# A change to a kernel

A Trainium2 kernel in Tile for eight cores. Each change is traced through the code before it is run; then its result is given, and at the end why.

## The inputs

From the reference program:

~~~python
D_MODEL = 2048
BATCH = 1
SEQ = 512
DEPTH = 1
CHUNK = 64
N_MEM = 256
RMS_EPS = 1e-5
NEG_INF = -1e30
A_HEAD_DIM = 64
A_WIDTH = D_MODEL // 4
A_HEADS = A_WIDTH // A_HEAD_DIM
A_PREV_CHUNKS = 8
A_MAX_REL = 128
B_HEAD_DIM = 64
B_WIDTH = D_MODEL // 2
B_HEADS = B_WIDTH // B_HEAD_DIM
B_LORA_W = 64
B_LORA_A = 64
B_LORA_V = 32
B_LORA_G = 160
B_GN_EPS = 64e-5
C_HEAD_DIM = 64
C_WIDTH = D_MODEL // 4
C_HEADS = C_WIDTH // C_HEAD_DIM
C_KV_HEADS = 2
C_KV_WIDTH = C_KV_HEADS * C_HEAD_DIM
C_WINDOW = 128
C_PREV_CHUNKS = C_WINDOW // CHUNK - 1
T5_BUCKETS = 32
T5_MAX_DIST = 128
MIX_WIDTH = A_WIDTH + B_WIDTH + C_WIDTH
X_HEADS = 4
X_HEAD_DIM = 128
X_WIDTH = X_HEADS * X_HEAD_DIM
D_FF = 4 * D_MODEL
B_SHIFT_SIZES = (B_WIDTH, B_WIDTH, B_WIDTH, B_LORA_W, B_LORA_A, B_LORA_G)
B_SHIFT_WIDTH = sum(B_SHIFT_SIZES)
B_SHIFT_SPLITS = [int(i) for i in np.cumsum(B_SHIFT_SIZES)[:-1]]
B_OFF = 3 * A_WIDTH
C_OFF = B_OFF + B_SHIFT_WIDTH
~~~

The reference program's inputs, by name, type and shape, before any split over the cores:

~~~text
x: bfloat16 [1, 512, 2048]
mem: bfloat16 [1, 256, 2048]
norm_mix: bfloat16 [1, 2048]
w_in: bfloat16 [1, 2048, 5664]
w_vres_down: bfloat16 [0, 2048, 32]
w_out: bfloat16 [1, 2048, 2048]
a_rel_bias: bfloat16 [1, 257, 8]
rwkv_mu: bfloat16 [1, 3360]
rwkv_mu_vres: bfloat16 [0, 32]
rwkv_w0: bfloat16 [1, 1024]
rwkv_w_up: bfloat16 [1, 64, 1024]
rwkv_a0: bfloat16 [1, 1024]
rwkv_a_up: bfloat16 [1, 64, 1024]
rwkv_v0: bfloat16 [0, 1024]
rwkv_v_up: bfloat16 [0, 32, 1024]
rwkv_g_up: bfloat16 [1, 160, 1024]
rwkv_k_k: bfloat16 [1, 1024]
rwkv_k_a: bfloat16 [1, 1024]
rwkv_r_k: bfloat16 [1, 16, 64]
rwkv_ln_w: bfloat16 [1, 1024]
rwkv_ln_b: bfloat16 [1, 1024]
c_sinks: bfloat16 [1, 8]
t5_bias: bfloat16 [32, 8]
norm_x: bfloat16 [1, 2048]
norm_mem: bfloat16 [1, 2048]
x_wq: bfloat16 [1, 2048, 512]
x_wk: bfloat16 [1, 2048, 512]
x_wv: bfloat16 [1, 2048, 512]
x_wo: bfloat16 [1, 512, 2048]
norm_mlp: bfloat16 [1, 2048]
mlp_w1: bfloat16 [1, 2048, 8192]
mlp_w2: bfloat16 [1, 8192, 2048]
norm_final: bfloat16 [2048]
~~~

## The kernel

This version passes the check below. Parts that the changes do not touch are left out, as marked.

~~~python
import math
import numpy as np
import concourse.bass as bass
import concourse.tile as tile
from concourse import mybir
from concourse.kernels.custom_comms.mesh import tile_mesh_allgather_device, tile_mesh_alltoall_device
BF = mybir.dt.bfloat16
F32 = mybir.dt.float32
F16 = mybir.dt.float16
FR = mybir.dt.float32r
OP = mybir.AluOpType
AF = mybir.ActivationFunctionType
AX = mybir.AxisListType
ALL8 = ("core_a", "core_b", "hbm")
GROUPS = [list(range(8))]
# ... lines 16 to 36 left out
def _consts():
# ... lines 38 to 63 left out
    out = {"eye": f16.pop("eye")}
# ... lines 65 to 67 left out
def kernel(tc, ins, outs):
    nc = tc.nc
    V, S, T, G = nc.vector, nc.scalar, nc.tensor, nc.gpsimd
    import ml_dtypes
    from contextlib import ExitStack
    es = ExitStack()
    es.enter_context(nc.allow_low_precision(reason="operands are rounded to the matmul dtype"))
# ... lines 75 to 80 left out
    big = es.enter_context(tc.tile_pool(name="big", bufs=1))
    cp = es.enter_context(tc.tile_pool(name="cp", bufs=1))
    wk_ = es.enter_context(tc.tile_pool(name="work", bufs=1))
    pp = es.enter_context(tc.tile_pool(name="psum", bufs=8, space=bass.MemoryType.PSUM))
    def psum(shape=(128, 512), dt=F32):
        return pp.tile(list(shape), dt, name="ps", tag="ps", bufs=5)
    def psua(shape=(128, 512), dt=F32):
        return pp.tile(list(shape), dt, name="pa", tag="pa", bufs=3)
    def v4(ap):
        return ap.rearrange("p (t c) -> p t c", t=4)
    def v8(ap):
        return ap.rearrange("p (c t) -> p c t", c=8)
    def fw(name, dt=F32, shape=(128, 512)):
        return wk_.tile(list(shape), dt, name=name, tag="f", bufs=16)
    def hw(name, shape=(128, 4, 128), dt=FR):
        return wk_.tile(list(shape), dt, name=name, tag="f", bufs=16)
    def k4(name, shape, dt=F32):
        return wk_.tile(list(shape), dt, name=name, tag="k4", bufs=2)
    order = ExitStack()
    order.enter_context(tc.manual_schedule())
# ... lines 101 to 108 left out
    S.dma_start(out=grow[:], in_=ins["norm_mix"][0].rearrange("(k p) -> k p", p=128))
    xt = big.tile([128, 4, 2048], BF, name="xt", tag="g16a")
# ... lines 111 to 120 left out
    for q, n in enumerate(vecs):
        G.dma_start(out=rows[q:q + 1, :], in_=ins[n][:, :])
    G.dma_start(out=rows[4:5, :], in_=ins["rwkv_r_k"][:, :, :].rearrange("a h d -> a (h d)"))
    for q, n in enumerate(("norm_x", "norm_mem", "norm_mlp")):
# ... lines 125 to 128 left out
    win = big.tile([128, 16, 1056], BF, name="win", tag="g33a")
    wv = ins["w_in"][0].rearrange("(k p) c -> p k c", p=128)
    for q in range(2):
        ks = slice(8 * q, 8 * q + 8)
        nc.sync.dma_start(out=win[:, ks, 0:288], in_=wv[:, ks, 4608:4896])
    wup = cp.tile([128, 128], BF, name="wup")
    gup = cp.tile([128, 2, 128], BF, name="gup")
    S.dma_start(out=wup[0:64, :], in_=ins["rwkv_w_up"][0])
    S.dma_start(out=wup[64:128, :], in_=ins["rwkv_a_up"][0])
    S.dma_start(out=gup[:, 0], in_=ins["rwkv_g_up"][0, 0:128])
    S.dma_start(out=gup[0:32, 1], in_=ins["rwkv_g_up"][0, 128:160])
    for i in (1, 0, 2):
        nc.sync.dma_start(out=win[:, :, 288 + 128 * i:416 + 128 * i], in_=wv[:, :, bass.ds(pid * 128 + 1536 + 1024 * i, 128)])
    arow = wk_.tile([1, 1024], BF, name="arow", tag="f", bufs=16)
# ... lines 143 to 147 left out
    G.dma_start(out=sink[:], in_=ins["c_sinks"][0:1, 0:1].broadcast_to((128, 1)))
    def C16(n):
        return cb[:, o16[n][0]:o16[n][0] + o16[n][1]]
    eyeb = C16("eye")
    cst = cp.tile([128, 8], F32, name="cst")
    for q, v in enumerate([1e-5, 64e-5, 10 * math.log(2.0), 1.0]):
        G.memset(cst[:, q:q + 1], v)
    EPS, GEPS, KB, ONE = (cst[:, q:q + 1] for q in range(4))
# ... lines 156 to 158 left out
    G.tensor_copy(out=eyeh[:], in_=eyeb)
    eyef = cp.tile([128, 128], F32, name="eyef")
    G.tensor_copy(out=eyef[:], in_=eyeb)
    vpid = V.partition_id()
    junk = wk_.tile([128, 2048], BF, name="junk", tag="kvall")
    junkd = wk_.tile([128, 2048], BF, name="junkd", tag="hT")
    ss = cp.tile([128, 8], F32, name="ss")
    rs = cp.tile([128, 8], F32, name="rs")
    psg = psum((128, 16), BF)
    T.transpose(psg[:], grow[:], eyeb[0:16, 0:16])
    gmix = cp.tile([128, 16], F32, name="gmix")
    V.tensor_copy(out=gmix[:], in_=psg[:])
    for t in range(4):
        if t % 2:
            S.activation(out=junk[:], in_=xt[:, t], func=AF.Square, accum_out=ss[:, t:t + 1])
        else:
            V.scalar_tensor_tensor(out=junkd[:], in0=xt[:, t], scalar=1.0, in1=xt[:, t], op0=OP.mult, op1=OP.mult, accum_out=ss[:, t:t + 1])
    S.activation(out=rs[:, 0:4], in_=ss[:, 0:4], func=AF.Ln, scale=1.0 / 2048, bias=EPS)
    S.activation(out=rs[:, 0:4], in_=rs[:, 0:4], func=AF.Exp, scale=-0.5)
    xTp = big.tile([128, 16, 514], F16, name="xTp", tag="g16b")
# ... lines 179 to 183 left out
    dg = fw("dg", F32, (128, 4, 128))
    for k in range(16):
        pt = psum((128, 512), BF)
        for t in range(4):
            T.transpose(pt[:, 128 * t:128 * t + 128], xt[:, t, 128 * k:128 * k + 128], eyeb)
        if k in (4, 7, 10, 13):
            S.activation(out=xT[:, k], in_=pt[:], func=AF.Copy, scale=gmix[:, k:k + 1])
        else:
            V.tensor_scalar(out=xT[:, k], in0=pt[:], scalar1=gmix[:, k:k + 1], scalar2=None, op0=OP.mult)
# ... lines 193 to 195 left out
    prb = psum()
    T.matmul(prb[:], onesf[:], dg[:].rearrange("p t c -> p (t c)"), start=True, stop=True)
    S.activation(out=rb, in_=prb[:], func=AF.Copy)
    psr = psum((128, 16), BF)
    T.transpose(psr[:], rows[:, :], eyeb[0:16, 0:16])
    pv = cp.tile([128, 16], F32, name="pv")
    V.tensor_copy(out=pv[:], in_=psr[:])
# ... lines 203 to 205 left out
    V.tensor_scalar(out=po[:], in0=pv[:], scalar1=-1.0, scalar2=1.0, op0=OP.mult, op1=OP.add)
    OMU = [po[:, 5 + q:6 + q] for q in range(6)]
    OKA = po[:, 3:4]
    xown = wk_.tile([128, 16, 65], F16, name="xown", tag="hT")
    V.tensor_copy(out=xown[:], in_=xTp[:, :, bass.ds(vpid * 64 + 1, 65)])
    rbo = cp.tile([128, 65], F32, name="rbo")
    V.tensor_copy(out=rbo[:], in_=rbp[:, bass.ds(vpid * 64 + 1, 65)])
    pl0 = psum()
# ... lines 214 to 224 left out
    for i, m in ((0, 128), (1, 128), (2, 32)):
        V.tensor_tensor(out=lp[0:m, i], in0=pl0[0:m, 65 * i:65 * i + 65], in1=rbo[0:m, :], op=OP.mult)
        V.tensor_scalar(out=lt[0:m, i], in0=lp[0:m, i, 0:64], scalar1=MU[3 + i][0:m, :], scalar2=None, op0=OP.mult)
        V.scalar_tensor_tensor(out=lt[0:m, i], in0=lp[0:m, i, 1:65], scalar=OMU[3 + i][0:m, :], in1=lt[0:m, i], op0=OP.mult, op1=OP.add)
    V.tensor_scalar(out=le[:, 0], in0=lt[:, 0], scalar1=two[:], scalar2=-30.0, op0=OP.mult, op1=OP.max)
    V.tensor_scalar(out=le[:, 1:3], in0=lt[:, 1:3], scalar1=-30.0, scalar2=None, op0=OP.max)
    S.activation(out=le[:], in_=le[:], func=AF.Exp, scale=-1.0)
    S.activation(out=le[:], in_=le[:], func=AF.Ln, bias=ONE)
    S.activation(out=le[:], in_=le[:], func=AF.Exp, scale=-1.0)
    V.tensor_copy(out=lg[64:128, 0], in_=lt[64:128, 0])
    V.tensor_scalar(out=lg[0:64, 0], in0=le[0:64, 0], scalar1=2.0, scalar2=-1.0, op0=OP.mult, op1=OP.add)
    V.tensor_copy(out=lg[:, 1:3], in_=le[:, 1:3])
    V.tensor_copy(out=cb[0:1, 128:129], in_=lg[0:1, 1, 0:1])
    nc.sync.dma_start(out=cb[:, 128:n16], in_=d16[:, 128:n16])
    V.tensor_copy(out=win[0:1, 0, 672:673], in_=lg[0:1, 1, 0:1])
# ... lines 240 to 243 left out
    lga = wk_.tile([128, 8, 3, 64], F16, name="lga", tag="kvall")
    tile_mesh_allgather_device(tc, lga[:].rearrange("p r a t -> p r (a t)"), lg[:].rearrange("p a t -> p (a t)"), "R p f -> S p R f", replica_groups=GROUPS)
# ... lines 246 to 252 left out
    def inproj(c0, m):
        ps = psum()
# ... lines 255 to 257 left out
    def shifted(ps, qi, name):
        P = fw("P")
        V.tensor_tensor(out=P[:], in0=ps[:], in1=rb, op=OP.mult)
        o = fw(name)
        S.activation(out=o[:], in_=P[:], func=AF.Copy, scale=OMU[qi])
        V.scalar_tensor_tensor(out=o[:, 1:512], in0=P[:, 0:511], scalar=MU[qi], in1=o[:, 1:512], op0=OP.mult, op1=OP.add)
        return o
    def rc(n, parts=128):
        t = cp.tile([128, o16[n][1]], FR, name="r_" + n)
# ... lines 267 to 270 left out
    pw = psum()
    T.matmul(v8(pw[:]), wup[0:64, :], lga[0:64, :, 0], start=True, stop=True)
    pa = psum()
    T.matmul(v8(pa[:]), wup[64:128, :], lga[64:128, :, 0], start=True, stop=True)
    blkr, cenr, eyer = rc("blk"), rc("cen", 64), rc("eye")
    onesr = rc("ones")
    sq = fw("sq", FR)
    S.activation(out=sq[:], in_=b_k[:], func=AF.Square, scale=KK)
    ld, av = fw("ld"), fw("av")
    for o, p, b in ((ld, pw, W0), (av, pa, A0)):
        V.tensor_scalar(out=o[:], in0=p[:], scalar1=b, scalar2=-60.0, op0=OP.add, op1=OP.max)
        S.activation(out=o[:], in_=o[:], func=AF.Exp, scale=-1.0)
        S.activation(out=o[:], in_=o[:], func=AF.Ln, bias=ONE)
        S.activation(out=o[:], in_=o[:], func=AF.Exp, scale=-1.0)
    gi = fw("gi")
    V.tensor_tensor_scan(out=gi[:], data0=C16("scan"), data1=ld[:], initial=0.0, op0=OP.mult, op1=OP.add)
    ge = fw("ge")
    V.tensor_tensor(out=ge[:], in0=gi[:], in1=ld[:], op=OP.subtract)
    DC = math.exp(-0.5)
    e1, e2, e3 = fw("e1"), fw("e2"), fw("e3")
    S.activation(out=e1[:], in_=ge[:], func=AF.Exp, scale=-DC)
    S.activation(out=e2[:], in_=gi[:], func=AF.Exp, scale=DC)
    S.activation(out=e3[:], in_=gi[:], func=AF.Exp, scale=-DC)
    pvv0 = inproj(544, 128)
    pk = psum()
    T.matmul(pk[:], blkr[:], sq[:], start=True, stop=True)
    pg = psum()
    T.matmul(v8(pg[:]), gup[:, 0], lga[:, :, 1], start=True, stop=False)
    last_pe = T.matmul(v8(pg[:]), gup[0:32, 1], lga[0:32, :, 2], start=False, stop=True)
    gate = wk_.tile([128, 512], F32, name="gate")
    last_act = S.activation(out=gate[:], in_=pg[:], func=AF.Copy)
    V.tensor_copy(out=arow[0:1, 257:640], in_=arow[0:1, 256:257].broadcast_to((1, 383)))
    p5 = psum()
    T.matmul(p5[0:1, 0:384], t5c[:, :], C16("oh"), start=True, stop=True)
    V.tensor_copy(out=arow[0:1, 640:1024], in_=p5[0:1, 0:384])
# ... lines 306 to 310 left out
    psb = psum((128, 80), BF)
    T.transpose(psb[:], rowb[:, :], eyeb[0:80, 0:80])
    pvb = cp.tile([128, 80], F32, name="pvb")
    V.tensor_copy(out=pvb[:], in_=psb[:])
    gx, gmem, gmlp, gfin = (pvb[:, 16 * q:16 * q + 16] for q in range(4))
# ... lines 316 to 319 left out
    wkv = big.tile([128, 16, 256], BF, name="wkv", tag="g8")
    nc.sync.dma_start(out=wkv[:, :, 0:128], in_=ins["x_wk"][0].rearrange("(k p) c -> p k c", p=128))
    nc.sync.dma_start(out=wkv[:, :, 128:256], in_=ins["x_wv"][0].rearrange("(k p) c -> p k c", p=128))
    woav = [big.tile([128, 8, 1024], BF, name="woa%d" % q, tag="g16" + "cd"[q]) for q in range(2)]
# ... lines 324 to 328 left out
    def op(eng, cost, reads, writes, fn, tag=None, base=0.0, ready=0.0, lat=0.25):
        units.append(dict(e=eng, c=cost, r=list(reads), w=list(writes), f=fn, tag=tag, base=base, ready=ready, lat=lat))
    D = {}
    for n in ("b_k", "b_r", "av", "e1", "e2", "e3"):
        op("X", 0, [], [n], lambda: None, "f")
    cols4 = [slice(128 * t, 128 * t + 128) for t in range(4)]
    hsl = [slice(0, 64), slice(64, 128)]
    def _():
        D["P"] = fw("P")
        V.tensor_tensor(out=D["P"][:], in0=pvv0[:], in1=rb, op=OP.mult)
    op("V", .6, [], ["P"], _, "f")
    def _():
        D["b_v"] = fw("b_v")
        S.activation(out=D["b_v"][:], in_=D["P"][:], func=AF.Copy, scale=OMU[2])
    op("S", .6, ["P"], ["b_v0"], _, "f")
    def _():
        o = D["b_v"]
        V.scalar_tensor_tensor(out=o[:, 1:512], in0=D["P"][:, 0:511], scalar=MU[2], in1=o[:, 1:512], op0=OP.mult, op1=OP.add)
    op("V", .66, ["P", "b_v0"], ["b_v"], _)
    def _():
        D["nr"] = fw("nr")
        V.tensor_scalar(out=D["nr"][:], in0=pk[:], scalar1=1e-24, scalar2=None, op0=OP.max)
    op("V", .6, [], ["nr0"], _, "f")
    def _():
        S.activation(out=D["nr"][:], in_=D["nr"][:], func=AF.Ln, scale=2.0 ** 20)
        S.activation(out=D["nr"][:], in_=D["nr"][:], func=AF.Exp, scale=-0.5, bias=KB)
    op("S", 1.2, ["nr0"], ["nr"], _)
    ga = big.tile([128, 4, 1024], FR, name="ga", tag="g16a")
    gb = big.tile([128, 4096], FR, name="gb", tag="g16b")
    AR, Bt, Kt = (ga[:, q].rearrange("p (t a c) -> p t a c", t=4, a=2) for q in range(3))
    RHS = [v4(ga[:, 3, 512 * q:512 * q + 512]) for q in range(2)]
    MT = [gb[:, 384 * q:384 * q + 384] for q in range(8)]
    Vt = v4(gb[:, 3072:3584])
    Dg = v8(gb[:, 3584:4096])
    acb = v8(e3[:])[:, :, 63:64].broadcast_to((128, 8, 64))
    LT = [wk_.tile([128, 4, 128], FR, name="LT%d" % q) for q in range(2)]
    bonus = wk_.tile([128, 512], F32, name="bonus")
    def _():
        D["kk"] = fw("kk")
        V.scalar_tensor_tensor(out=D["kk"][:], in0=b_k[:], scalar=KK, in1=D["nr"][:], op0=OP.mult, op1=OP.mult)
    op("V", .66, ["nr", "b_k"], ["kk"], _, "f")
    def _():
        D["ae"] = fw("ae")
        V.tensor_tensor(out=D["ae"][:], in0=av[:], in1=e2[:], op=OP.mult)
    op("V", .6, ["av", "e2"], ["ae"], _, "f")
    op("V", .6, ["kk", "e1"], ["AR0"], lambda: V.scalar_tensor_tensor(out=AR[:, :, 0], in0=v4(D["kk"][:]), scalar=-1.0, in1=v4(e1[:]), op0=OP.mult, op1=OP.mult))
    bkt = wk_.tile([128, 2, 512], FR, name="bkt", tag="hT")
    bt, kt = bkt[:, 0], bkt[:, 1]
    btf, ktf = bt.bitcast(F32), kt.bitcast(F32)
    op("V", .6, ["kk", "ae"], ["bt"], lambda: V.tensor_tensor(out=bt, in0=D["kk"][:], in1=D["ae"][:], op=OP.mult))
    def _():
        D["km"] = fw("km")
        G.tensor_scalar(out=D["km"][:], in0=av[:], scalar1=KA, scalar2=OKA, op0=OP.mult, op1=OP.add)
# ... lines 382 to 388 left out
    op("V", .6, ["km", "e2"], ["kt"], lambda: V.tensor_tensor(out=kt, in0=D["km"][:], in1=e2[:], op=OP.mult))
    op("V", .6, ["b_r", "e3"], ["AR1"], lambda: V.tensor_tensor(out=AR[:, :, 1], in0=v4(b_r[:]), in1=v4(e3[:]), op=OP.mult))
    def _():
        D["bh"] = fw("bh")
        G.tensor_tensor(out=v8(D["bh"][:]), in0=v8(btf), in1=acb, op=OP.mult)
    op("G", 1.0, ["bt", "e3"], ["bh"], _, "f")
    def _():
        D["kh"] = fw("kh")
        G.tensor_tensor(out=v8(D["kh"][:]), in0=v8(ktf), in1=acb, op=OP.mult)
    op("G", 1.0, ["kt", "e3"], ["kh"], _, "f")
    op("G", 1.0, ["e3", "!qa14", "!ka14", "!va14"], ["Dg"], lambda: G.tensor_tensor(out=Dg, in0=C16("eye2").unsqueeze(1).broadcast_to((128, 8, 64)), in1=acb, op=OP.mult))
    def lvl(n):
        return C16(n).unsqueeze(1).broadcast_to((128, 4, 128))
    eye4 = eyeb.unsqueeze(1).broadcast_to((128, 4, 128))
    sm3 = C16("mask3")[:, 128:256].unsqueeze(1).broadcast_to((128, 4, 128))
    def mm4(key, lhs, rhs):
        def f():
            D[key] = psum()
# ... lines 407 to 409 left out
    def tok4(key, src):
        def f():
            D[key] = psum()
# ... lines 413 to 416 left out
    for h in range(2):
        hs = hsl[h]
        op("PE", .5, ["AR0", "bt"], ["pl%d" % h], mm4("pl%d" % h, lambda t, hs=hs: AR[hs, t, 0], lambda t, hs=hs: bt[hs, cols4[t]]), "ps")
        op("PE", .5, ["AR0", "bt"], ["pt%d" % h], mm4("pt%d" % h, lambda t, hs=hs: bt[hs, cols4[t]], lambda t, hs=hs: AR[hs, t, 0]), "ps")
        def _(h=h):
            X = D["X%d_1" % h] = hw("X")
            V.tensor_tensor(out=X[:], in0=v4(D["pl%d" % h][:]), in1=lvl("lv1"), op=OP.mult)
        op("V", .6, ["pl%d" % h], ["X0%d" % h], _, "f")
        def _(h=h):
            X = D["X%d_1" % h]
            V.tensor_tensor(out=X[:], in0=X[:].bitcast(F32), in1=eye4, op=OP.add)
        op("V", .6, ["X0%d" % h], ["X%d_1" % h], _)
        op("V", .6, ["pt%d" % h], ["LT%d" % h], lambda h=h: V.tensor_tensor(out=LT[h][:], in0=v4(D["pt%d" % h][:]), in1=sm3, op=OP.mult))
        for b in (2, 4, 8, 16, 32):
            xk, yk = "X%d_%d" % (h, b // 2), "Y%d_%d" % (h, b // 2)
# ... lines 432 to 434 left out
            def _(yk=yk, py_=py_):
                D[yk] = hw("XT")
                S.activation(out=D[yk][:], in_=v4(D[py_][:]), func=AF.Copy)
# ... lines 438 to 442 left out
            if b < 32:
                op("PE", .47, [yk, mk], [nk], mm4(nk, lambda t, yk=yk: D[yk][:, t], lambda t, mk=mk: D[mk][:, t]), "ps")
                xn = "X%d_%d" % (h, b)
                def _(xn=xn, nk=nk, xk=xk):
                    D[xn] = hw("X")
                    V.tensor_tensor(out=D[xn][:], in0=v4(D[nk][:]), in1=D[xk][:].bitcast(F32), op=OP.add)
                op("V", .6, [nk, xk], [xn], _, "f")
            else:
                op("PE", .47, [yk, mk], [nk], mm4(nk, lambda t, mk=mk: D[mk][:, t], lambda t, yk=yk: D[yk][:, t]), "ps")
                def _(h=h, nk=nk, yk=yk):
                    XTR[h] = fw("XTR%d" % h, FR, (128, 4, 128))
                    V.tensor_tensor(out=XTR[h][:], in0=v4(D[nk][:]), in1=D[yk][:].bitcast(F32), op=OP.add)
                op("V", .6, [nk, yk], ["XTR%d" % h], _, "f")
    for t in range(4):
        for h in range(2):
            i = h * 4 + t
            hs = hsl[h]
            def _(i=i, hs=hs, t=t):
                pm = D["pm%d" % i] = psum()
# ... lines 462 to 464 left out
            op("V", .47, ["pm%d" % i], ["MT%d" % i], lambda i=i: V.tensor_tensor(out=MT[i], in0=D["pm%d" % i][:, 128:512], in1=C16("mask3"), op=OP.mult))
    op("PE", .5, ["AR0"], ["pta"], tok4("pta", lambda t: AR[:, t, 0].bitcast(F32)), "ps")
    def _():
        for h in range(2):
            S.activation(out=RHS[h][:, :, 0:64], in_=v4(D["pta"][:])[:, :, hsl[h]], func=AF.Copy)
    op("S", .7, ["pta"], ["RA"], _)
    op("PE", .5, ["b_v"], ["ptv"], tok4("ptv", lambda t: D["b_v"][:, cols4[t]]), "ps")
    op("S", .5, ["ptv", "!qa14", "!ka14", "!va14"], ["Vt"], lambda: S.activation(out=Vt, in_=v4(D["ptv"][:]), func=AF.Copy))
    for dst, src in ((Bt, "bh"), (Kt, "kh")):
        op("PE", .5, [src], ["tk" + src], tok4("tk" + src, lambda t, src=src: D[src][:, cols4[t]]), "ps")
        op("S", .5, ["tk" + src, "BK0"], ["t0" + src], lambda dst=dst, src=src: S.activation(out=dst[0:64, :, 0], in_=v4(D["tk" + src][0:64, :]), func=AF.Copy))
        op("S", .5, ["tk" + src, "BK0"], ["t1" + src], lambda dst=dst, src=src: S.activation(out=dst[64:128, :, 1], in_=v4(D["tk" + src][64:128, :]), func=AF.Copy))
    def _():
        plv = D["plv"] = psum()
# ... lines 479 to 483 left out
    for h in range(2):
        op("S", .3, ["plv"], ["RV%d" % h], lambda h=h: S.activation(out=RHS[h][:, :, 64:128], in_=D["plv"][:, 256 * h:256 * h + 256].rearrange("p (i c) -> p i c", i=4), func=AF.Copy))
    def _():
        D["rkk"] = fw("rkk", FR)
        V.scalar_tensor_tensor(out=D["rkk"][:], in0=b_r[:], scalar=RK, in1=D["km"][:], op0=OP.mult, op1=OP.mult)
    op("V", .66, ["km", "b_r"], ["rkk"], _, "f")
    def _():
        D["pb"] = psum()
        T.matmul(D["pb"][:], blkr[:], D["rkk"][:], start=True, stop=True)
    op("PE", .3, ["rkk"], ["pb"], _, "ps")
    op("V", .6, ["pb", "b_v"], ["bon0"], lambda: V.tensor_tensor(out=bonus[:], in0=D["pb"][:], in1=D["b_v"][:], op=OP.mult))
    def _():
        G.tensor_scalar(out=bonus[:], in0=bonus[:], scalar1=LNB, scalar2=None, op0=OP.add)
# ... lines 497 to 501 left out
    py = [None, None]
    for h in range(2):
        hs = hsl[h]
        op("PE", .47, ["XTR%d" % h, "RA", "RV%d" % h], ["pu%d" % h], mm4("pu%d" % h, lambda t, h=h: XTR[h][:, t], lambda t, h=h: RHS[h][:, t]), "ps")
        def _(h=h):
            WU[h] = fw("WU%d" % h, FR, (128, 4, 128))
            (V.tensor_copy if h else S.copy)(out=WU[h][:], in_=v4(D["pu%d" % h][:]))
        op("V" if h else "S", .55, ["pu%d" % h], ["WU%d" % h], _, "f")
        def _(h=h, hs=hs):
            pf = D["pf%d" % h] = psum()
# ... lines 512 to 515 left out
        def _(h=h):
            Phi[h] = fw("Phi%d" % h, FR)[0:64, :]
            S.activation(out=Phi[h], in_=D["pf%d" % h][0:64, :], func=AF.Copy)
        op("S", .5, ["pf%d" % h], ["Phi%d" % h], _, "f")
        def _(h=h, hs=hs):
            pq = D["pq%d" % h] = psum()
            for c in range(8):
                t, o = c // 2, c % 2
                cs = slice(64 * c, 64 * c + 64)
# ... lines 525 to 527 left out
        def _(h=h):
            Q[h] = fw("Q%d" % h, FR)[0:64, :]
            V.tensor_copy(out=Q[h], in_=D["pq%d" % h][0:64, :])
        op("V", .6, ["pq%d" % h], ["Q%d" % h], _, "f")
        def _(h=h, hs=hs):
            pz = D["pz%d" % h] = psum()
# ... lines 534 to 537 left out
        def _(h=h):
            ZT[h] = fw("ZT%d" % h, FR)[0:64, :]
            S.activation(out=ZT[h], in_=D["pz%d" % h][0:64, :], func=AF.Copy)
# ... lines 541 to 543 left out
        for c in range(1, 7):
            cs = slice(64 * c, 64 * c + 64)
            def _(h=h, c=c, cs=cs):
                ps = D["ps%d_%d" % (h, c)] = psum()
                T.matmul(ps[0:64, 0:64], Phi[h][:, cs], state(h, c - 1), start=True, stop=True)
            op("PE", .1, ["Phi%d" % h, "S%d_%d" % (h, c - 1) if c > 1 else "Q%d" % h], ["ps%d_%d" % (h, c)], _, "ps")
            def _(h=h, c=c, cs=cs):
                if c == 1:
                    sts[h] = fw("S%d" % h, FR)
                V.tensor_tensor(out=sts[h][0:64, cs], in0=D["ps%d_%d" % (h, c)][0:64, 0:64], in1=Q[h][:, cs].bitcast(F32), op=OP.add)
            op("V", .15, ["ps%d_%d" % (h, c), "Q%d" % h], ["S%d_%d" % (h, c)], _, "f" if c == 1 else None)
        last = None
        for t in range(4):
            def _(h=h, hs=hs, t=t):
                if t == 0:
                    py[h] = psum()
                T.matmul(py[h][0:64, cols4[t]], WU[h][:, t, 64:128], MT[h * 4 + t][:, 0:128], start=True, stop=False)
                T.matmul(py[h][0:64, cols4[t]], Vt[:, t, hs], MT[h * 4 + t][:, 256:384], start=False, stop=False)
                for c in (2 * t, 2 * t + 1):
                    if c:
                        c2 = slice(64 * c, 64 * c + 64)
                        T.matmul(py[h][0:64, c2], state(h, c - 1), ZT[h][:, c2], start=False, stop=(c == 2 * t + 1))
            need = ["WU%d" % h, "ZT%d" % h, "Q%d" % h] + ["MT%d" % (4 * h + t_) for t_ in range(4)]
            need += ["S%d_%d" % (h, c) for c in (2 * t - 1, 2 * t) if c > 0] + ([last] if last else [])
            last = "py%d_%d" % (h, t)
            op("PE", .4, need, [last], _, "ps" if t == 0 else None)
        def _(h=h):
            Yh[h] = fw("Yh%d" % h, FR)[0:64, :]
            (V.tensor_copy if h else S.copy)(out=Yh[h], in_=py[h][0:64, :])
        op("V" if h else "S", .55, ["py%d_%d" % (h, t) for t in range(4)], ["Yh%d" % h], _, "f")
    def _():
        D["pc"] = psum()
# ... lines 576 to 578 left out
    def _():
        D["sq2"] = fw("sq2", FR)
        S.activation(out=D["sq2"][:], in_=D["pc"][:], func=AF.Square)
    op("S", .5, ["pc"], ["sq2"], _, "f")
    def _():
        D["pv2"] = psum()
        T.matmul(D["pv2"][:], blkr[:], D["sq2"][:], start=True, stop=True)
    op("PE", .3, ["sq2"], ["pv2"], _, "ps")
    def _():
        gr = D["gr"] = fw("gr")
        S.activation(out=gr[:], in_=D["pv2"][:], func=AF.Ln, scale=1.0 / 64, bias=GEPS)
        S.activation(out=gr[:], in_=gr[:], func=AF.Exp, scale=-0.5)
    op("S", 1.2, ["pv2"], ["gr"], _, "f")
    def _():
        D["yb"] = fw("yb")
        V.tensor_tensor(out=D["yb"][:], in0=D["pc"][:], in1=gate[:], op=OP.mult)
    op("V", .6, ["pc", "bonus"], ["yb"], _, "f")
    def _():
        V.tensor_tensor(out=D["yb"][:], in0=D["yb"][:], in1=D["gr"][:], op=OP.mult)
# ... lines 598 to 600 left out
    op("V", .4, ["yb2", "bonus"], ["ybh"], lambda: V.tensor_tensor(out=ybh[:], in0=v8(D["yb"][:]), in1=v8(bonus[:]), op=OP.add))
# ... lines 602 to 607 left out
    W = {}
    for n, c0, rdy in (("qa", 672, 45.0), ("ka", 800, 48.0), ("va", 928, 50.0)):
        for k in range(0, 16, 2):
            def _(n=n, c0=c0, k=k):
                if k == 0:
                    D[n] = psua()
# ... lines 614 to 616 left out
    op("V", .6, ["qa14"], ["qAC"], lambda: V.scalar_tensor_tensor(out=qAC[:], in0=D["qa"][:], scalar=0.125, in1=rb, op0=OP.mult, op1=OP.mult))
    op("V", .6, ["ka14"], ["kAC"], lambda: V.tensor_tensor(out=kAC[:], in0=D["ka"][:], in1=rb, op=OP.mult))
    op("V", .6, ["va14"], ["vAC"], lambda: V.tensor_tensor(out=vAC[:], in0=D["va"][:], in1=rb, op=OP.mult))
    def _():
        wob = W["wob"] = big.tile([128, 8, 2048], BF, name="wob", tag="g33a")
        nc.sync.dma_start(out=wob[:], in_=wo[512:1536].rearrange("(r p) c -> p r c", p=128))
    op("SP", .5, ["!qa14", "!ka14", "!va14"], ["wob"], _)
    def _():
        D["pba"] = psua()
# ... lines 626 to 628 left out
    op("S", .5, ["pba"], ["ba0"], lambda: S.activation(out=ba[:], in_=D["pba"][:], func=AF.Copy))
    op("G", .3, ["ba0"], ["ba"], lambda: G.memset(ba[0:64, 448:512], -1e30))
    def _():
        D["pbc"] = psua()
# ... lines 633 to 636 left out
    op("S", .35, ["pbc"], ["bc0"], lambda: S.activation(out=bc[:], in_=D["pbc"][:, 0:256], func=AF.Copy))
# ... lines 638 to 642 left out
    def _():
        D["pvt"] = psua((128, 512), F16)
# ... lines 645 to 647 left out
    op("S", .5, ["pvt"], ["vtok"], lambda: S.activation(out=vtok[:], in_=v4(D["pvt"][:]), func=AF.Copy))
    yAC = wk_.tile([128, 8, 64], F16, name="yAC")
    seq, seq2 = [], []
    for part in range(2):
        for t in range(4):
            hs, qs = hsl[part], cols4[t]
            t0 = 0 if part == 0 else max(t - 1, 0)
            nb = t - t0 + 1
            n = 128 * nb
            u = "%d_%d" % (part, t)
            def _(part=part, t=t, t0=t0, n=n, hs=hs, qs=qs, u=u):
                pl = D["lg" + u] = psua()
                bias_t = ba[:, 512 - n:512] if part == 0 else bc[:, 256 - n:256]
                T.matmul(pl[:, 0:n], eyeb, bias_t, start=True, stop=False)
                T.matmul(pl[:, 0:n], qAC[hs, qs], kAC[hs, 128 * t0:128 * (t + 1)], start=False, stop=True)
            op("PE", .1 + .12 * nb, ["qAC", "kAC", "bc" if part else "ba"] + seq[-2:-1], ["lg" + u], _, "pa")
            seq.append("!tp" + u)
            def _(part=part, n=n, u=u):
                sm = D["sm" + u] = wk_.tile([128, 4], F32, name="sm", tag="sm", bufs=4)
                V.reduce_max(out=sm[:, 1:2], in_=D["lg" + u][:, 0:n], axis=AX.X, negate=True)
                if part == 1:
                    V.tensor_tensor(out=sm[:, 1:2], in0=sm[:, 1:2], in1=nsink[:], op=OP.min)
            op("V", .15 + .12 * nb, ["lg" + u], ["mx" + u], _, "sm")
            def _(part=part, n=n, u=u):
                sm = D["sm" + u]
                pr = D["pr" + u] = wk_.tile([128, 512], F16, name="pr", tag="pr", bufs=2)
                S.activation(out=pr[:, 0:n], in_=D["lg" + u][:, 0:n], func=AF.Exp, bias=sm[:, 1:2], accum_out=sm[:, 2:3])
                if part == 1:
                    S.activation(out=sm[:, 3:4], in_=sink[:], func=AF.Exp, bias=sm[:, 1:2])
            op("S", .3 + .1 * nb, ["lg" + u, "mx" + u], ["ex" + u], _, "pr")
            def _(part=part, n=n, u=u):
                sm, pr = D["sm" + u], D["pr" + u]
                if part == 1:
                    V.tensor_tensor(out=sm[:, 2:3], in0=sm[:, 2:3], in1=sm[:, 3:4], op=OP.add)
                V.reciprocal(out=sm[:, 2:3], in_=sm[:, 2:3])
                V.tensor_scalar(out=pr[:, 0:n], in0=pr[:, 0:n], scalar1=sm[:, 2:3], scalar2=None, op0=OP.mult)
            op("V", .3 + .05 * nb, ["ex" + u, "mx" + u], ["nm" + u], _)
            def _(nb=nb, u=u):
                D["tp" + u] = psua((128, 512), F16)
                for b in range(nb):
                    T.transpose(D["tp" + u][:, cols4[b]], D["pr" + u][:, cols4[b]], eyeh[:])
            op("PE", .08 * nb, ["nm" + u, "ex" + u, "!vtok"] + seq2[-2:-1], ["tp" + u], _, "pa")
            def _(n=n, u=u):
                D["pT" + u] = wk_.tile([128, 512], F16, name="prt", tag="prt", bufs=2)
                S.activation(out=D["pT" + u][:, 0:n], in_=D["tp" + u][:, 0:n], func=AF.Copy)
            op("S", .2 + .08 * nb, ["tp" + u], ["pT" + u], _, "prt")
            def _(part=part, t=t, t0=t0, nb=nb, hs=hs, qs=qs, u=u):
                po_ = D["po" + u] = psua((128, 128))
                for b in range(nb):
                    T.matmul(po_[hs, :], vtok[:, t0 + b, hs], D["pT" + u][:, cols4[b]], start=(b == 0), stop=(b == nb - 1))
            op("PE", .07 * nb, ["vtok", "pT" + u], ["ap" + u], _, "pa")
            seq2.append("!ap" + u)
            op("S", .25, ["ap" + u], ["yA" + u], lambda t=t, hs=hs, u=u: S.activation(out=yAC[hs, 2 * t:2 * t + 2], in_=D["po" + u][hs, :].rearrange("p (c t) -> p c t", c=2), func=AF.Copy))
    def _():
        W["rAC"] = wk_.tile([128, 8, 64], F16, name="rAC", tag="s1")
        tile_mesh_alltoall_device(tc, W["rAC"][:], yAC[:], replica_groups=GROUPS)
    op("G", 1.5, ["yA%d_%d" % (p, t) for p in range(2) for t in range(4)], ["rAC"], _, lat=5.5)
    def _():
        junk2 = wk_.tile([128, 2048], BF, name="junk2", tag="kvall")
        for q in range(2):
            S.activation(out=junk2[:, 512 * q:512 * q + 512], in_=mt[:, 512 * q:512 * q + 512], func=AF.Square, accum_out=ss[:, 4 + q:5 + q])
        D["junk2"] = junk2
    op("S", 1.1, [], ["sqa"], _, base=15, ready=51.0)
    def _():
        junk2 = D["junk2"]
        for q in range(2, 4):
            S.activation(out=junk2[:, 512 * q:512 * q + 512], in_=mt[:, 512 * q:512 * q + 512], func=AF.Square, accum_out=ss[:, 4 + q:5 + q])
    op("S", 1.1, ["sqa"], ["sqm"], _, base=15)
    op("V", .15, ["sqm"], ["rs5"], lambda: V.tensor_reduce(out=rs[:, 5:6], in_=ss[:, 4:8], axis=AX.X, op=OP.add))
    def _():
        S.activation(out=rs[:, 4:5], in_=rs[:, 5:6], func=AF.Ln, scale=1.0 / 2048, bias=EPS)
        S.activation(out=rs[:, 4:5], in_=rs[:, 4:5], func=AF.Exp, scale=-0.5)
# ... lines 720 to 722 left out
        V.tensor_scalar(out=D["dgm"][:], in0=eyef[:], scalar1=rs[:, 4:5], scalar2=None, op0=OP.mult)
    op("V", .15, ["rsm"], ["dgm"], _)
    for q in range(4):
        def _(q=q):
            D["mp%d" % q] = psua((128, 512), BF)
            for k in range(4):
                T.transpose(D["mp%d" % q][:, cols4[k]], mt[:, 128 * (4 * q + k):128 * (4 * q + k) + 128], eyeb)
        op("PE", .3, [], ["mp%d" % q], _, "pa", ready=51.0, base=6)
        def _(q=q):
            if "mT" not in D:
                D["mT"] = k4("mT", (128, 16, 128), F16)
            V.tensor_tensor(out=D["mT"][:, 4 * q:4 * q + 4], in0=v4(D["mp%d" % q][:]), in1=gmem[:, 4 * q:4 * q + 4].unsqueeze(2).broadcast_to((128, 4, 128)), op=OP.mult)
# ... lines 735 to 737 left out
    def _():
        D["prm"] = psua()
        T.matmul(D["prm"][:, 0:128], onesf[:], D["dgm"][:], start=True, stop=True)
    op("PE", .4, ["dgm"], ["prm"], _, "pa")
    op("V", .2, ["prm"], ["rbm"], lambda: V.tensor_copy(out=rbm[:], in_=D["prm"][:, 0:128]))
    for n in ("mk", "mv"):
        for q in range(2):
            def _(n=n, q=q):
                if q == 0:
                    D[n] = psua()
# ... lines 748 to 751 left out
    op("V", .2, ["mk1", "rbm"], ["kv0"], lambda: V.tensor_tensor(out=kv[:, 0:128], in0=D["mk"][:, 0:128], in1=rbm[:], op=OP.mult))
    op("V", .2, ["mv1", "rsm"], ["kv1"], lambda: V.tensor_scalar(out=kv[:, 128:256], in0=D["mv"][:, 0:128], scalar1=rs[:, 4:5], scalar2=None, op0=OP.mult))
    def _():
        W["kvall"] = wk_.tile([128, 8, 256], F16, name="kvall", tag="kvall")
        tile_mesh_allgather_device(tc, W["kvall"][:], kv[:], "R p f -> S p R f", replica_groups=GROUPS)
    op("G", 1.5, ["kv0", "kv1", "!rAC"], ["kvall"], _, base=-15.0)
# ... lines 758 to 761 left out
    for q in range(2):
        def _(q=q):
            D["xp%d" % q] = psua((128, 512), BF)
            for k in range(8):
                T.transpose(D["xp%d" % q][:, 64 * k:64 * k + 64], D["xo"][:, 128 * (8 * q + k):128 * (8 * q + k) + 128], eyeb[0:64, 0:64])
        op("PE", .5, ["xo"], ["xp%d" % q], _, "pa")
        def _(q=q):
            if "hT" not in D:
                D["hT"] = wk_.tile([128, 16, 64], F32, name="hT", tag="hT")
            S.activation(out=D["hT"][:, 8 * q:8 * q + 8], in_=v8(D["xp%d" % q][:]), func=AF.Copy)
        op("S", .5, ["xp%d" % q] + ["!pm%d" % i for i in range(8)] + ["!bh", "!kh"], ["hT%d" % q], _)
        for m in range(8):
            def _(q=q, m=m):
                if m == 0:
                    D["wa%d" % q] = psua()
# ... lines 777 to 779 left out
        op("V", .73, ["wa%d_7" % q, "hT%d" % q], ["hA%d" % q], base=-25.0, fn=lambda q=q: V.tensor_tensor(out=D["hT"][:, 8 * q:8 * q + 8], in0=v8(D["wa%d" % q][:]), in1=D["hT"][:, 8 * q:8 * q + 8], op=OP.add))
    def _():
        W["wqa"] = big.tile([128, 8, 512], BF, name="wqa", tag="g8")
        W["wqb"] = big.tile([128, 8, 512], BF, name="wqb", tag="g8b")
        for q, n in enumerate(("wqa", "wqb")):
            nc.sync.dma_start(out=W[n][:], in_=ins["x_wq"][0, 1024 * q:1024 * q + 1024].rearrange("(k p) c -> p k c", p=128))
    op("SP", .5, ["!mk1", "!mv1"], ["wq"], _, base=10.0)
    def _():
        w10 = W["w10"] = big.tile([128, 8, 1024], BF, name="w10", tag="g16a")
        nc.sync.dma_start(out=w10[:], in_=ins["mlp_w1"][0, 0:1024].rearrange("(k p) c -> p k c", p=128))
    op("SP", .5, ["!ZT0", "!ZT1", "!Q0", "!Q1", "!wq"], ["w10"], _)
    made = {k: i for i, u in enumerate(units) for k in u["w"]}
# ... lines 792 to 794 left out
    for i, ps in enumerate(pred):
        for p in ps:
            succ[p].append(i)
    tail = [0.0] * len(units)
    def tail_of(i):
        if not tail[i]:
            u = units[i]
            tail[i] = u["c"] + max([u["base"]] + [u["lat"] + tail_of(j) for j in succ[i]])
        return tail[i]
    for i in range(len(units)):
        tail_of(i)
    bufs = {"x": 9, "ps": 5, "pa": 3, "f": 16, "sm": 4, "pr": 2, "prt": 2}
# ... lines 807 to 820 left out
    for i, u in enumerate(units):
# ... lines 822 to 824 left out
    end, free_at = {}, {e: 44.0 for e in ("PE", "V", "S", "G", "SP", "X")}
    held = {t: [] for t in bufs}
    order_ = []
    todo = set(range(len(units)))
    while todo:
        cand = []
        for i in todo:
# ... lines 832 to 835 left out
            if u["tag"]:
                if len(held[u["tag"]]) >= bufs[u["tag"]]:
# ... lines 838 to 841 left out
            cand.append((st_, i))
        assert cand, ({t: [units[k]["w"][0] for k in h] for t, h in held.items()}, [units[i]["w"][0] for i in todo if all(p in end for p in pred[i])])
        first = min(cand)[0]
        near = [(-tail[i], st_, i) for st_, i in cand if st_ <= first + 0.15]
        _n, st_, i = min(near)
        u = units[i]
        if u["tag"]:
            h_ = held[u["tag"]]
            if len(h_) >= bufs[u["tag"]]:
                done = [(max(end[j] for j in users[k]), k) for k in h_ if all(j in end for j in users[k])]
                h_.remove(min(done)[1])
            h_.append(i)
        end[i] = st_ + u["c"]
        free_at[u["e"]] = end[i]
        todo.remove(i)
        order_.append(i)
    if 0: print('UTIL', {e: [round(sum(max(0, min(end[i], a + 10) - max(end[i] - units[i]['c'], a)) for i in order_ if units[i]['e'] == e) * 10) for a in range(40, 120, 10)] for e in ('PE', 'V', 'S', 'G')})
    if 0: [print('OP', round(end[i] - units[i]['c'], 2), units[i]['c'], units[i]['e'], units[i]['w'][0], round(tail[i], 1)) for i in order_]
    if 0: print('SCHED', [(n, round(end[made[n]],1)) for n in ('bt','X0_1','X0_2','X0_8','XTR0','WU0','S0_6','ybh','yA0_3','yA1_3','rAC','kvall','wq','w10','wa1_7')])
    for i in order_:
        units[i]["f"]()
    order.close()
    hT = D["hT"]
    w11 = big.tile([128, 8, 1024], BF, name="w11", tag="g16b")
    xwot = big.tile([128, 8192], BF, name="xwot", tag="g16d")
    tile_mesh_alltoall_device(tc, rB[:], ybh[:], replica_groups=GROUPS)
# ... lines 868 to 871 left out
    wob, kvall = W["wob"], W["kvall"]
    xwo = xwot[:].rearrange("p (k c) -> p k c", k=4)
    w1 = [W["w10"], w11]
    def rstd_of(h, name):
        s2 = k4("s2", (128, 16, 64), FR)
        S.activation(out=s2[:], in_=h, func=AF.Square)
        ps = psum()
        for m in range(16):
            T.matmul(ps[:, 0:64], onesr[:], s2[:, m], start=(m == 0), stop=(m == 15))
        lnv = wk_.tile([128, 64], F32, name="ln_" + name)
        S.activation(out=lnv[:], in_=ps[:, 0:64], func=AF.Ln, scale=1.0 / 2048, bias=EPS)
        return lnv
    hg = wk_.tile([128, 16, 64], F16, name="hg", tag="f", bufs=16)
    for q in range(2):
        ph = psum()
        for m in range(8):
            mm = 8 * q + m
            for k in range(8):
                T.matmul(ph[:, 64 * m:64 * m + 64], wob[:, k, 128 * mm:128 * mm + 128], rB[:, k], start=(k == 0), stop=(k == 7))
        V.tensor_tensor(out=hT[:, 8 * q:8 * q + 8], in0=v8(ph[:]), in1=hT[:, 8 * q:8 * q + 8], op=OP.add)
        V.tensor_tensor(out=hg[:, 8 * q:8 * q + 8], in0=hT[:, 8 * q:8 * q + 8], in1=gx[:, 8 * q:8 * q + 8].unsqueeze(2).broadcast_to((128, 8, 64)), op=OP.mult)
    ln1 = rstd_of(hT[:], "n1")
    r1 = wk_.tile([128, 64], F32, name="r1")
    S.activation(out=r1[:], in_=ln1[:], func=AF.Exp, scale=-0.5)
    pq2 = psum()
    for h in range(4):
        for k in range(16):
            T.matmul(pq2[:, 64 * h:64 * h + 64], W["wqb" if k // 8 else "wqa"][:, k % 8, 128 * h:128 * h + 128], hg[:, k], start=(k == 0), stop=(k == 15))
    qT = wk_.tile([128, 4, 64], F16, name="qT")
    V.scalar_tensor_tensor(out=qT[:], in0=pq2[:, 0:256].rearrange("p (h t) -> p h t", h=4), scalar=128.0 ** -0.5, in1=r1[:].unsqueeze(1).broadcast_to((128, 4, 64)), op0=OP.mult, op1=OP.mult)
    plg = psum()
    for h in range(4):
        T.matmul(plg[64 * (h // 2):64 * (h // 2) + 64, 256 * (h % 2):256 * (h % 2) + 256].rearrange("p (a c) -> p a c", a=2), qT[:, h], kvall[:, 2 * h:2 * h + 2, 0:128], start=True, stop=True)
    mx = wk_.tile([128, 2], F32, name="mx")
    V.reduce_max(out=mx[:], in_=plg[:].rearrange("p (a c) -> p a c", a=2), axis=AX.X, negate=True)
    pe_ = hw("pe_", (128, 2, 256), F16)
    sx = wk_.tile([128, 2], F32, name="sx")
    for a in range(2):
        S.activation(out=pe_[:, a], in_=plg[:, 256 * a:256 * a + 256], func=AF.Exp, bias=mx[:, a:a + 1], accum_out=sx[:, a:a + 1])
    V.reciprocal(out=sx[:], in_=sx[:])
    for a in range(2):
        V.tensor_scalar(out=pe_[:, a], in0=pe_[:, a], scalar1=sx[:, a:a + 1], scalar2=None, op0=OP.mult)
    ppt = psum((128, 512), F16)
    for a in range(2):
        for m in range(2):
            b = 2 * a + m
            T.transpose(ppt[:, 128 * b:128 * b + 128], pe_[:, a, 128 * m:128 * m + 128], eyeh[:])
    pTs = hw("pTs", (128, 4, 128), F16)
    V.tensor_copy(out=pTs[:], in_=v4(ppt[:]))
    poT = psum()
    for h in range(4):
        a, hh = h % 2, h // 2
        for m in range(2):
            T.matmul(poT[:, 64 * h:64 * h + 64], kvall[:, 2 * h + m, 128:256], pTs[:, 2 * a + m, 64 * hh:64 * hh + 64], start=(m == 0), stop=(m == 1))
    oT = wk_.tile([128, 4, 64], F16, name="oT")
    V.tensor_copy(out=oT[:], in_=poT[:, 0:256].rearrange("p (h t) -> p h t", h=4))
    Gt2 = big.tile([128, 8192], BF, name="Gt2", tag="g16c")[:].rearrange("p (q r c) -> p q r c", q=2, r=8)
    Gt = [Gt2[:, q].rearrange("p r (k t) -> p r k t", k=8) for q in range(2)]
    for q in range(2):
        ph = psum()
        for m in range(8):
            mm = 8 * q + m
            for k in range(4):
                T.matmul(ph[:, 64 * m:64 * m + 64], xwo[:, k, 128 * mm:128 * mm + 128], oT[:, k], start=(k == 0), stop=(k == 3))
        ksl = slice(8 * q, 8 * q + 8)
        V.tensor_tensor(out=hT[:, ksl], in0=v8(ph[:]), in1=hT[:, ksl], op=OP.add)
        hm = wk_.tile([128, 8, 64], BF, name="hm", tag="f", bufs=16)
        V.tensor_tensor(out=hm[:], in0=hT[:, ksl], in1=gmlp[:, ksl].unsqueeze(2).broadcast_to((128, 8, 64)), op=OP.mult)
        tile_mesh_allgather_device(tc, Gt2[:, q], hm[:].rearrange("p k t -> p (k t)"), "R p f -> S p R f", replica_groups=GROUPS)
    ln2 = rstd_of(hT[:], "n2")
    r2 = wk_.tile([128, 64], F32, name="r2")
    S.activation(out=r2[:], in_=ln2[:], func=AF.Exp, scale=-1.0)
    w2 = big.tile([128, 8, 2048], BF, name="w2", tag="g33a")
    G.tensor_copy(out=w2[0:1, 0, 0:1], in_=Gt2[0:1, 1, 7, 511:512])
    nc.sync.dma_start(out=w2[:], in_=ins["mlp_w2"][0].rearrange("(k p) c -> p k c", p=128))
    hid = big.tile([128, 8, 512], BF, name="hid", tag="g8")
    for m0 in (0, 4):
        phs = [psum() for _ in range(4)]
        for q in range(2):
            for m in range(4):
                for k in range(8):
                    T.matmul(v8(phs[m][:]), w1[q][:, k, 128 * (m0 + m):128 * (m0 + m) + 128], Gt[q][:, :, k], start=(q == 0 and k == 0), stop=(q == 1 and k == 7))
                if q == 1:
# ... lines 955 to 997 stand in the diff
~~~

## The check

Each version is built for the chip and then run in the instruction-level simulator with its race detector on. The run must end, and the outputs must be finite and agree with the reference within bounds. A version can fail by a data race, a semaphore race, a deadlock, NaN or inf, wrong values, a read of memory that it has not written, or a refusal by the build. The simulator fills memory that was never written with NaN and refuses most reads of bytes that still belong to an earlier tile. Tile gives a tile its slot at its first write; tiles of one tag take their slots in the order in which the code first writes them, while other ready work may be reordered; a deadlock over slots is found when the kernel is built.

## Change 1, to the kernel above

~~~diff
--- before.py
+++ after.py
@@ -955,43 +955,90 @@
                     rl = fw("rl")
                     S.activation(out=rl[:], in_=phs[m][:], func=AF.Relu)
                     V.tensor_tensor(out=hid[:, m0 + m], in0=rl[:], in1=rl[:], op=OP.mult)
-    acc = wk_.tile([128, 16, 64], F32, name="acc", tag="kvall")
-    b0 = 0
+    acc = wk_.tile([128, 8, 2, 64], F32, name="acc", tag="kvall")
     sr = xwot[:].rearrange("p (a b c) -> p a b c", a=2, b=2)
-    for piece, nb in enumerate((4, 4, 4, 3, 1)):
-        snd = sr[:, piece % 2, 0, 0:512 * nb].rearrange("p (b s t) -> p b s t", b=nb, s=8)
-        rcv = sr[:, piece % 2, 1, 0:512 * nb].rearrange("p (s b t) -> p s b t", b=nb, s=8)
+    hv = hT[:].rearrange("p (h k) t -> p k h t", h=2)
+    gv = gfin.rearrange("p (h k) -> p k h", h=2)
+    oall = big.tile([128, 8, 1026], BF, name="oall", tag="g16b")
+    pieces = ((0, 2), (2, 2), (4, 2), (6, 1), (7, 1))
+    rcvs = []
+    orows = []
+    sums = []
+    def post_a(p):
+        k0, n = pieces[p]
+        ks = slice(k0, k0 + n)
+        rcv = rcvs[p]
+        a = acc[:, ks]
+        a3 = a.rearrange("p k h t -> p (k h) t")
+        r2b = r2[:].unsqueeze(1).broadcast_to((128, 2 * n, 64))
+        if p == len(pieces) - 1:
+            pr_ = psua()
+            for r in range(8):
+                T.matmul(pr_[:, 0:128 * n], eyeb, rcv[:, r].rearrange("p b t -> p (b t)"), start=(r == 0), stop=(r == 7))
+            V.tensor_tensor(out=a3, in0=pr_[:, 0:128 * n].rearrange("p (b t) -> p b t", t=64), in1=r2b, op=OP.mult)
+        else:
+            V.tensor_reduce(out=a3, in_=rcv.rearrange("p r b t -> p b t r"), axis=AX.X, op=OP.add)
+            V.tensor_tensor(out=a3, in0=a3, in1=r2b, op=OP.mult)
+        V.tensor_tensor(out=hv[:, ks], in0=hv[:, ks], in1=a, op=OP.add)
+        sq = fw("sqp", FR)[:, 0:128 * n].rearrange("p (k h t) -> p k h t", k=n, h=2)
+        S.activation(out=sq, in_=hv[:, ks], func=AF.Square)
+        ot = fw("otp", BF)[:, 0:128 * n].rearrange("p (k t h) -> p k t h", k=n, h=2)
+        for k in range(n):
+            V.tensor_tensor(out=ot[:, k].rearrange("p t h -> p h t"), in0=hv[:, k0 + k], in1=gv[:, k0 + k].unsqueeze(2).broadcast_to((128, 2, 64)), op=OP.mult)
+        return sq, ot
+    def post_b(p, sq, ot):
+        k0, n = pieces[p]
+        last = p == len(pieces) - 1
+        if not sums:
+            sums.append(psua())
+        for k in range(n):
+            for h in range(2):
+                T.matmul(sums[0][:, 0:2], sq[:, k, h].unsqueeze(2).broadcast_to((128, 64, 2)), onesr[:, 0:2], start=(p == 0 and k == 0 and h == 0), stop=(last and k == n - 1 and h == 1))
+        pt = psua((128, 512), BF)
+        for k in range(n):
+            T.transpose(pt[:, 128 * k:128 * k + 128], ot[:, k].rearrange("p t h -> p (t h)"), eyeb)
+        w = 128 * n + (2 if last else 0)
+        orow = wk_.tile([128, w], BF, name="orow%d" % p, tag="f", bufs=16)
+        if last:
+            r3 = wk_.tile([128, 1], F32, name="r3")
+            S.activation(out=r3[:], in_=sums[0][:, 0:1], func=AF.Ln, scale=1.0 / 2048, bias=EPS)
+            S.activation(out=orow[:, 128 * n:w].bitcast(F32), in_=r3[:], func=AF.Exp, scale=-0.5)
+            V.tensor_copy(out=orow[:, 0:128 * n], in_=pt[:, 0:128 * n])
+        else:
+            S.activation(out=orow[:, 0:128 * n], in_=pt[:, 0:128 * n], func=AF.Copy)
+        tile_mesh_allgather_device(tc, oall[:, :, 128 * k0:128 * k0 + w], orow[:], "R p f -> S p R f", replica_groups=GROUPS)
+    tail = ExitStack()
+    tail.enter_context(tc.manual_schedule())
+    for p, (k0, n) in enumerate(pieces):
+        nb = 2 * n
+        snd = sr[:, p % 2, 0, 0:512 * nb].rearrange("p (b s t) -> p b s t", b=nb, s=8)
+        rcvs.append(sr[:, p % 2, 1, 0:512 * nb].rearrange("p (s b t) -> p s b t", b=nb, s=8))
+        pend = None
         for b in range(nb):
-            mm = b0 + b
+            mm = k0 + b // 2 + 8 * (b % 2)
             ph = psum()
             for k in range(8):
                 T.matmul(ph[:], w2[:, k, 128 * mm:128 * mm + 128], hid[:, k], start=(k == 0), stop=(k == 7))
-            if b % 2:
-                V.tensor_copy(out=snd[:, b], in_=v8(ph[:]))
+            if b == nb - 1 and nb == 2:
+                V.tensor_copy(out=snd[:, b, 0:4], in_=v8(ph[:])[:, 0:4])
+                S.activation(out=snd[:, b, 4:8], in_=v8(ph[:])[:, 4:8], func=AF.Copy)
             else:
                 S.activation(out=snd[:, b], in_=v8(ph[:]), func=AF.Copy)
-        tile_mesh_alltoall_device(tc, rcv, snd, "R p b S t -> S p R b t", replica_groups=GROUPS)
-        V.tensor_reduce(out=acc[:, b0:b0 + nb], in_=rcv.rearrange("p r b t -> p b t r"), axis=AX.X, op=OP.add)
-        b0 += nb
-    V.tensor_tensor(out=acc[:], in0=acc[:], in1=r2[:].unsqueeze(1).broadcast_to((128, 16, 64)), op=OP.mult)
-    V.tensor_tensor(out=hT[:], in0=hT[:], in1=acc[:], op=OP.add)
-    ln3 = rstd_of(hT[:], "n3")
-    r3 = wk_.tile([128, 64], F32, name="r3")
-    S.activation(out=r3[:], in_=ln3[:], func=AF.Exp, scale=-0.5)
-    V.tensor_tensor(out=hT[:], in0=hT[:], in1=gfin.unsqueeze(2).broadcast_to((128, 16, 64)), op=OP.mult)
-    ot = wk_.tile([128, 8, 64, 2], BF, name="ot", tag="f", bufs=16)
-    V.tensor_tensor(out=ot[:].rearrange("p k t h -> p h k t"), in0=hT[:].rearrange("p (h k) t -> p h k t", h=2), in1=r3[:].unsqueeze(1).unsqueeze(1).broadcast_to((128, 2, 8, 64)), op=OP.mult)
-    oall2 = big.tile([128, 2, 8, 512], BF, name="oall2", tag="g16b")
-    for q in range(2):
-        oall = oall2[:, q]
-        pt = psum((128, 512), BF)
-        for k in range(4):
-            T.transpose(pt[:, 128 * k:128 * k + 128], ot[:, 4 * q + k].rearrange("p t h -> p (t h)"), eyeb)
-        orow = wk_.tile([128, 512], BF, name="orow", tag="f", bufs=16)
-        if q:
-            V.tensor_copy(out=orow[:], in_=pt[:])
-        else:
-            S.activation(out=orow[:], in_=pt[:], func=AF.Copy)
-        tile_mesh_allgather_device(tc, oall, orow[:], "R p f -> S p R f", replica_groups=GROUPS)
-        nc.sync.dma_start(out=outs[0][0].rearrange("(r t) (h f) -> (t h) r f", r=8, h=2)[:, :, 512 * q:512 * q + 512], in_=oall)
+            if p and b == nb - 1 - (nb == 4):
+                pend = post_a(p - 1)
+        tile_mesh_alltoall_device(tc, rcvs[p], snd, "R p b S t -> S p R b t", replica_groups=GROUPS)
+        if pend:
+            post_b(p - 1, *pend)
+    p = len(pieces) - 1
+    post_b(p, *post_a(p))
+    ov = outs[0][0].rearrange("(r t) (h f) -> (t h) r f", r=8, h=2)
+    for q in range(4):
+        for r in (2 * q, 2 * q + 1):
+            sc = oall[:, r, 1024:1026].bitcast(F32)
+            if r % 2:
+                S.activation(out=oall[:, r, 0:1024], in_=oall[:, r, 0:1024], func=AF.Copy, scale=sc)
+            else:
+                V.tensor_scalar(out=oall[:, r, 0:1024], in0=oall[:, r, 0:1024], scalar1=sc, scalar2=None, op0=OP.mult)
+        nc.sync.dma_start(out=ov[:, 2 * q:2 * q + 2, :], in_=oall[:, 2 * q:2 * q + 2, 0:1024])
+    tail.close()
     es.close()
~~~

### Trace

1. Diff, in order.
   - `acc` becomes `[128, 8, 2, 64]` F32, tag `kvall`.
   - Views `hv` and `gv` fold hT and gfin by halves.
   - `oall` is `[128, 8, 1026]` BF, tag `g16b`, replacing `oall2`.
   - `pieces` gives five pieces in k; each k carries both halves h.
   - `post_a`: reduce (PE for the last piece), scale by r2, add to hT, square, multiply by gfin. Tags `f` and `pa`.
   - `post_b`: sums of squares into one long-lived `pa` bank, transposes into another, `orow` in `f`, one allgather per piece.
   - A second `manual_schedule` scope; `tail` is rebound.
   - The loop splits one PSUM evacuation over V and S when nb is 2.
   - The end scales `oall` per rank in place and stores four times.

2. Space. A row of `oall` is 8*1026*2 = 16416 bytes. `xTp`, already under `g16b`, is 16*514*2 = 16448, so the slot does not grow. `acc` is 8*2*64*4 = 4096 bytes, the same as `kvall` with 8*256*2. The `f` tiles `sqp` (2048), `otp` (1024) and `orow` (512, 256 or 260) fit that slot. `ot`, `ln_n3` and the wide `r3` go. Nothing grows.

3. Does each feature land in the right place? `mm = k0 + b // 2 + 8 * (b % 2)`: for p=0, b=0..3 gives 0, 8, 1, 9; for p=2, 4, 12, 5, 13; for p=4, 7, 15. So b = 2*kk + h. `a3` merges (k h) in that order, and `hv[:, k]` holds rows k and k+8 of hT, as mm does. All sixteen appear once.

4. Are the rcv buffers overwritten too early? `sr` halves hold 2048 elements and 512*nb peaks at 2048. Parity p%2 gives halves 0,1,0,1,0. `post_a(p - 1)` is written before alltoall p, so piece 0's receive half is read during trip 1 and rewritten by alltoall 2. Trip 3 reads half 0 for piece 2, and alltoall 4 rewrites it. The send half follows the same alternation. Both are ordinary accesses to `xwot`, so Tile orders write after read locally; the collective helper, already used on this buffer with this parity, carries the cross-core part, and its body is not printed.

5. When does `pend` get set? For nb=4 the condition is b==2; for nb=2 it is b==1. Trips 1 to 4 each meet it once, trip 0 never because p is 0. `post_b` then runs for 0..3 and the closing line does 4. The PE branch with `pr_` runs only for 4. Each `rcv[:, r]` there is 2*64 contiguous, and eight matmuls with start at r=0 sum the ranks.

6. PSUM slots under manual order: can they deadlock? `pa` has three. `sums[0]` takes one at post_b(0) and is last read in post_b(4). Each `pt` takes one and is released by the copy to `orow`, written before the next `pt`. At the end `sums`, `pr_` and the last `pt` are at most three, and `pr_` has been read by then. If slots were handed out as a strict ring, the fourth tile would wait on `sums`; Tile allocates from a free pool, and the scheduler's `h_.remove(min(done)[1])` relies on the same. It closes. The `ph` tiles use five `ps` slots and each is evacuated in its own trip.

7. The accumulation in `sums`: start only for p=0, k=0, h=0; stop only at the last. The bank is its own, so no other group's start clears its bits; the Trainium skill's PSUM page says the clear covers the whole bank and the quadrants written, which matters only for bank sharing. Later transposes go to other banks.

8. Shapes of that matmul. The stationary `sq[:, k, h].unsqueeze(2).broadcast_to((128, 64, 2))` has 128 columns in (t, j), the output has 128 partitions and 2 columns, and the moving operand is `onesr[:, 0:2]`; both operands are FR. Partition 2t+j gets the sum over p for token t, identical for both j. Over 16 calls the total is over 2048 features. The transposed `ot` has rows (t h), so the scale matches its row. A step-0 stationary is new here; the operand's free dims are ordinary step and count pairs, so nothing printed forbids it.

9. Two engines on one bank: V reads `v8(ph[:])[:, 0:4]` and S reads `[:, 4:8]`. The PSUM page makes read against read a collision too. Both are accesses to one tile, and Tile's bank tracker serializes same-bank pairs of two engines within a tensor. Closed.

10. The bitcast. `orow` is 130 wide for the last piece; bytes 256..259 take one F32. In `oall` the scale starts at r*2052 + 2048 bytes, a multiple of 4, and the partition step 8208 is even. V writes 0:128, S writes 128:130, and the gather of w=130 reads both. The low half of an F32 read as BF may spell a NaN; only a byte copy handles it in the printed code, and every compute read is `.bitcast(F32)`. Whether the simulator tests values inside a gather is not printed.

11. Coverage of `oall`: columns 0-256, 256-512, 512-768, 768-896, 896-1026. Full for all eight ranks. The scaling reads 0:1024 and 1024:1026, both gathered. `w11`, the former owner of `g16b`, is last read by the MLP matmuls, whose results feed `hid`; the slot waits for that release.

12. Operands: `scale=sc` and `scalar1=sc` are [128,1] F32. The in-place scale writes 0:1024, not the scalar. The store waits on both V and S by tile dependencies. Its slice of `ov` is 128 x 2 x 1024 on both sides. Order of rounding: BF before r3 and again after adds one relative BF rounding only.

13. Queue order across cores: for p=1 and p=2, where nb=4, alltoall p needs the S copy at b=3, behind the Square that waits on alltoall p-1. Alltoall p-1 was issued earlier on every core, and the gather p-1 comes after alltoall p everywhere. No cycle. Rebinding `tail` comes after the last use of the list.

14. Forecast: no fault follows from the printed lines. The riskiest new access is the F32 scale carried inside the BF `orow`, closed by the aligned offsets and the `.bitcast(F32)` on the receiving side; the step-0 stationary is the next risk. A pass is expected.

Verdict before the run: it passes the check (chance of passing: 72 in 100).

### Result

The version was refused by the build.

~~~text
AssertionError: matmul: the stationary operand (lhsT) lowers to [[512, 128], [1, 64], [0, 2]], which must be a [K, M] pattern with exactly one free dimension (got 3 dims including the partition dim); slice or rearrange lhsT so its free dims merge (the compiler back end: "RHS AP can only have one free dimension")
~~~

## Why change 1 failed

Another version passed the same check. Against the failing version (the hunks that bear on the fault; one other is left out):

~~~diff
--- before.py
+++ after.py
@@ -980,8 +980,9 @@
             V.tensor_reduce(out=a3, in_=rcv.rearrange("p r b t -> p b t r"), axis=AX.X, op=OP.add)
             V.tensor_tensor(out=a3, in0=a3, in1=r2b, op=OP.mult)
         V.tensor_tensor(out=hv[:, ks], in0=hv[:, ks], in1=a, op=OP.add)
-        sq = fw("sqp", FR)[:, 0:128 * n].rearrange("p (k h t) -> p k h t", k=n, h=2)
-        S.activation(out=sq, in_=hv[:, ks], func=AF.Square)
+        sq = fw("sqp", FR)[:, 0:256 * n].rearrange("p (b t e) -> p b t e", b=2 * n, e=2)
+        for h in range(2):
+            S.activation(out=sq.rearrange("p (k h) t e -> p k h t e", h=2)[:, :, h], in_=hv[:, ks, h].unsqueeze(3).broadcast_to((128, n, 64, 2)), func=AF.Square)
         ot = fw("otp", BF)[:, 0:128 * n].rearrange("p (k t h) -> p k t h", k=n, h=2)
         for k in range(n):
             V.tensor_tensor(out=ot[:, k].rearrange("p t h -> p h t"), in0=hv[:, k0 + k], in1=gv[:, k0 + k].unsqueeze(2).broadcast_to((128, 2, 64)), op=OP.mult)
@@ -993,7 +994,7 @@
             sums.append(psua())
         for k in range(n):
             for h in range(2):
-                T.matmul(sums[0][:, 0:2], sq[:, k, h].unsqueeze(2).broadcast_to((128, 64, 2)), onesr[:, 0:2], start=(p == 0 and k == 0 and h == 0), stop=(last and k == n - 1 and h == 1))
+                T.matmul(sums[0][:, 0:2], sq[:, 2 * k + h].rearrange("p t e -> p (t e)"), onesr[:, 0:2], start=(p == 0 and k == 0 and h == 0), stop=(last and k == n - 1 and h == 1))
         pt = psua((128, 512), BF)
         for k in range(n):
             T.transpose(pt[:, 128 * k:128 * k + 128], ot[:, k].rearrange("p t h -> p (t h)"), eyeb)
~~~

The build stops at the new sums matmul in `post_b`, whose stationary operand is `sq[:, k, h].unsqueeze(2).broadcast_to((128, 64, 2))`. `sq` lies in an `f` slot whose row is 512 FR elements, so the partition pair is `[512, 128]`. The 64 tokens give `[1, 64]` and the broadcast adds `[0, 2]`. Two neighbouring dims merge only if the outer step equals the inner step times the inner count. Here that is 0 * 2 = 0 against an outer step of 1, so they stay apart and the operand has three dims with the partition dim. The rule comes from the message: lhsT must be a [K, M] pattern with exactly one free dimension.

The two printed hunks of the passing version remove it. The Square now writes every token twice into `sq`, laid out `"p (b t e) -> p b t e"`, by reading `hv` through a step-0 broadcast on ScalarE. The matmul then takes `sq[:, 2 * k + h].rearrange("p t e -> p (t e)")`: inner step 1 and count 2, outer step 2, which merges into 128 elements at step 1. The 128 stationary columns keep their order and values, so this cures the operand and does not hide the check.

On a chip. The build refuses this version, so no program exists and nothing reaches a chip.

The trace in hindsight. Step 8 went wrong. It found the right operand and wrote that "the operand's free dims are ordinary step and count pairs, so nothing printed forbids it", closing on the absence of a rule and without testing whether the dims merge. The printed matmuls gave a cue: every other stationary operand is a plain slice, such as `w2[:, k, 128 * mm:128 * mm + 128]`, or has one free run, while patterns of several dims such as `lga[0:64, :, 0]` and `v8(pw[:])` stand on the moving or output side. The TensorE page's LDWEIGHTS also loads columns, with a single column step named for fast weight load. Writing out `[1, 64], [0, 2]` would have shown an unmergeable pair.

Step 14 named this operand only as "the next risk" and ranked the F32 scale in `orow` above it. No run shows whether the bitcast would have failed. Step 10's "partition step 8208 is even" is in elements; in bytes it is 16416.

To carry over. When a change gives a matmul a new stationary operand, write its step and count pairs and check that the free dims merge into one; a step-0 broadcast inside a unit-step dim does not.
